# A change to a kernel

A Trainium2 kernel in raw Bass. Each change is traced through the code before it is run; then its result is given, and at the end why.

## The inputs

From the reference program:

~~~python
D_MODEL = 2048
BATCH = 1
SEQ = 512
DEPTH = 1
CONV_GROUPS = 8
CONV_WIDTH = D_MODEL // 2
CONV_K = 3
SGU_GROUPS = 8
SGU_WIDTH = D_MODEL // 2
SGU_GROUP_DIM = SGU_WIDTH // SGU_GROUPS
CHUNK = 128
N_BRANCH = 2
BRANCH_WIDTH = CONV_WIDTH
D_IN = 3 * CONV_WIDTH + 2 * SGU_WIDTH + N_BRANCH * D_MODEL
N_EXPERT_GROUPS = 4
EXPERTS_PER_GROUP = 8
N_EXPERTS = N_EXPERT_GROUPS * EXPERTS_PER_GROUP
TOP_K = 2
D_EXPERT = D_MODEL // 4
MOE_BLOCK = 128
EPS = 1e-6
kernel_name = "hybrid_conv_sgu_hmoe_block"
_drawn_inputs = setup_inputs
def setup_inputs(seed: int = 0) -> dict:
    key = jax.random.key(seed)
    ks = jax.random.split(key, 24)
    def nrm(k, shape, scale):
        return jax.random.normal(k, shape, jnp.float32) * scale
    d = D_MODEL
    return {
        "x": nrm(ks[0], (BATCH, SEQ, d), 1.0),
        "norm1_g": 1.0 + nrm(ks[1], (DEPTH, d), 0.02),
        "w_in": nrm(ks[2], (DEPTH, d, D_IN), d ** -0.5),
        "b_gate": nrm(ks[3], (DEPTH, N_BRANCH * d), 0.02),
        "conv_w": nrm(ks[4], (DEPTH, CONV_K, CONV_WIDTH), CONV_K ** -0.5),
        "ln_v_g": 1.0 + nrm(ks[5], (DEPTH, SGU_WIDTH), 0.02),
        "ln_v_b": nrm(ks[6], (DEPTH, SGU_WIDTH), 0.02),
        "sgu_w": nrm(ks[7], (DEPTH, SGU_GROUPS, CHUNK, CHUNK), CHUNK ** -0.5),
        "sgu_b": 1.0 + nrm(ks[8], (DEPTH, SGU_GROUPS, CHUNK), 0.02),
        "w_branch": nrm(ks[9], (DEPTH, N_BRANCH, BRANCH_WIDTH, d), BRANCH_WIDTH ** -0.5),
        "w_out": nrm(ks[10], (DEPTH, d, d), d ** -0.5),
        "norm2_g": 1.0 + nrm(ks[11], (DEPTH, d), 0.02),
        "router_g": nrm(ks[12], (DEPTH, d, N_EXPERT_GROUPS), d ** -0.5),
        "router_g_b": nrm(ks[13], (DEPTH, N_EXPERT_GROUPS), 0.01),
        "router_e": nrm(ks[14], (DEPTH, d, N_EXPERTS), d ** -0.5),
        "router_e_b": nrm(ks[15], (DEPTH, N_EXPERTS), 0.01),
        "w_gate": nrm(ks[16], (DEPTH, N_EXPERTS, d, D_EXPERT), d ** -0.5),
        "w_up": nrm(ks[17], (DEPTH, N_EXPERTS, d, D_EXPERT), d ** -0.5),
        "w_down": nrm(ks[18], (DEPTH, N_EXPERTS, D_EXPERT, d), D_EXPERT ** -0.5),
        "final_g": 1.0 + nrm(ks[19], (d,), 0.02),
    }
def setup_inputs(seed=0):
    import zlib
    import numpy as np
    out = dict(_drawn_inputs(seed))
    spreads = {}
    factors = {'b_gate': 3.573,
     'ln_v_g': 18.981,
     'ln_v_b': 21.524,
     'sgu_b': 14.431,
     'router_g_b': 17.749,
     'router_e_b': 22.021,
     'final_g': 8.479,
     'norm2_g': 4.738}
    for name, (base, spread) in spreads.items():
        noise = np.random.default_rng([zlib.crc32(name.encode()), seed]).standard_normal(out[name].shape)
        drawn = base * np.exp(spread * noise) if base else spread * noise
        out[name] = __import__('jax').numpy.asarray(drawn.astype(out[name].dtype))
    for name, factor in factors.items():
        out[name] = (out[name] * factor).astype(out[name].dtype)
    return out
~~~

## The kernel

This version passes the check below. Parts that the changes do not touch are left out, as marked.

~~~python
from contextlib import ExitStack
import concourse.bass as bass
from concourse import mybir
P = 128
F32 = mybir.dt.float32
F32R = mybir.dt.float32r
BF16 = mybir.dt.bfloat16
I32 = mybir.dt.int32
ALU = mybir.AluOpType
ACT = mybir.ActivationFunctionType
AX = mybir.AxisListType.X
EPS = 1e-6
CB = 512
CK = 2
RAW_SLOTS = 4
SPLIT_SLOTS = 2
EK = 4
CAP = 64
MAX_OVER = 16
RING = 8
def hybrid_block(nc, x, norm1_g, mixer_w, b_gate, conv_w, ln_v_g, ln_v_b, sgu_w, sgu_b,
                 norm2_g, router_w, router_b, expert_w, final_g, consts, out):
    _, N, D = x.shape
    W = ln_v_g.shape[1]
    G = sgu_w.shape[1]
    KT, NT, WT = D // P, N // P, W // P
    KC, WC = KT // CK, WT // CK
    DB, WB = D // CB, W // CB
    MB = CB // P
    assert NT == 4 and MB == 4 and sgu_w.shape[2] == P
    EG = 4
    E = router_w.shape[2] - EG
    EPG = E // EG
    PAIRS = E // 2
    assert CAP + (P // E) * 2 * CAP >= N and 2 * N // (CAP + 1) < MAX_OVER
    KX = D // (EK * P)
    DX = D // CB
# ... lines 38 to 40 left out
    x_v = x[0].rearrange("(m p) d -> p m d", p=P)
# ... lines 42 to 45 left out
    Q_MERGE = Q_U + WB * KC
    Q_OUT = Q_MERGE + DB * 2 * (KC + WC)
    Q_END = Q_OUT + DB * KC
    with ExitStack() as ctx:
        def sb(name, shape, dt=F32):
            return ctx.enter_context(nc.sbuf_tensor(name, shape, dt))
        def sem(name):
            return ctx.enter_context(nc.semaphore(name))
        const = sb("const", [P, consts.shape[1]])
        ident, wide = const[:, 0:P], const[:, P:5 * P]
        iota_c = const[:, 5 * P:5 * P + CAP]
        iota_u = const[:, 5 * P + CAP:5 * P + CAP + MAX_OVER]
        desc_g = const[:, 5 * P + CAP + MAX_OVER:5 * P + CAP + MAX_OVER + EG]
        desc_e = const[:, 5 * P + CAP + MAX_OVER + EG:5 * P + CAP + MAX_OVER + EG + EPG]
        constb = sb("constb", [P, 4, P], BF16)
        before, ones, cand_e, cand_r = (constb[:, k] for k in range(4))
        pos = sb("pos", [P, NT, E])
        w32 = sb("w32", [P, NT, E])
        pc, wc = sb("pc", [P, NT, 2]), sb("wc", [P, NT, 2])
        wsl = sb("wsl", [P, 1])
        over_n, over_e = sb("over_n", [1, 1], I32), sb("over_e", [1, MAX_OVER], I32)
# ... lines 67 to 73 stand in the diff
        bnst = sb("bnst", [P, NT, 2, 6])
        bnag = sb("bnag", [P, NT, 2])
        BASE = 24544
        assert nc.sbuf_base <= BASE, nc.sbuf_base
        def at(name, shape, dt, kib):
            return nc.alloc_sbuf_tensor_at(name, shape, dt, offset=BASE + int(kib * 1024))
        xh, xl = at("xh", [P, KT, N], F32R, 0), at("xl", [P, KT, N], F32R, 32)
        mh, ml = at("mh", [P, KT, N], F32R, 0), at("ml", [P, KT, N], F32R, 32)
        yah, yal = at("yah", [P, WT, N], F32R, 64), at("yal", [P, WT, N], F32R, 80)
        ybh, ybl = at("ybh", [P, WT, N], F32R, 96), at("ybl", [P, WT, N], F32R, 112)
        xnat = at("xnat", [P, NT, D], F32, 64)
        g1bc = at("g1bc", [P, D], F32, 96)
        wsraw = at("wsraw", [P, G, P], F32, 104)
        cbuf = at("cbuf", [P, MB, N], F32, 96)
        xc = at("xc", [P, MB, N + 2], F32, 104)
        lng, lnb = at("lng", [P, W], F32, 116), at("lnb", [P, W], F32, 120)
        h = at("h", [P, NT, D], F32, 64)
        v = at("v", [P, NT, W], F32, 128)
        wst = at("wst", [P, G, P], F32, 144)
        sgub = at("sgub", [P, G, P], F32, 148)
        mx = at("mx", [P, MB, N], F32, 152)
        mrg = at("mrg", [P, KT, N], F32, 128)
        raw = at("raw", [P, RAW_SLOTS, CK, CB], F32, 160)
        wh = at("wh", [P, SPLIT_SLOTS, CK, CB], F32R, 176)
        wl = at("wl", [P, SPLIT_SLOTS, CK, CB], F32R, 184)
        sg = at("sg", [P, MB, N], F32, 192)
        ring = [at(f"ring{s}", [P, EK, CB], F32, 96 + 8 * s) for s in range(RING)]
        xn = at("xn", [P, NT, D], F32, 160)
        g2bc = at("g2bc", [P, D], F32, 56)
        xb = at("xb", [P, 3, NT, D], BF16, 0)
        xt = at("xt", [P, 2, KT, P], F32, 48)
        xg = [at("xg0", [P, KT, P], F32, 48), at("xg1", [P, KT, P], F32, 184)]
        hh, sl = at("hh", [P, CB], F32, 56), at("sl", [P, CB], F32, 58)
        ht = at("ht", [P, EK, P], F32, 60)
        selb = at("selb", [P, NT, P], BF16, 62)
        self_ = at("self_", [P, NT, P], F32, 160)
        selt = at("selt", [P, NT, P], F32R, 162)
        yh, yl = at("yh", [P, 2, CB], F32R, 164), at("yl", [P, 2, CB], F32R, 168)
        fgbc = at("fgbc", [P, D], F32, 176)
        place = [192 * 1024]
        def rt(name, shape, dt=F32):
            t = nc.alloc_sbuf_tensor_at(name, shape, dt, offset=BASE + place[0])
            n = 4 if dt == F32 else 2
            for k in shape[1:]:
# ... lines 118 to 131 left out
        m32b = rt("m32b", [P, NT, E], BF16)
        msum = rt("msum", [P, E])
        m128 = rt("m128", [P, E, P // E], BF16)
# ... lines 135 to 138 left out
        unit_ohb = rt("unit_ohb", [P, MAX_OVER], BF16)
        over_nf = rt("over_nf", [P, 1])
        ps = ctx.enter_context(nc.psum_tensor("ps", [P, 8, CB], F32))
        x_in = [sem(f"x_in{m}") for m in range(NT)]
        g1_in = sem("g1_in")
        ws_in = sem("ws_in")
        small_in = sem("small_in")
# ... lines 146 to 151 stand in the diff
        hi_done, lo_done, pe_chunk = sem("hi_done"), sem("lo_done"), sem("pe_chunk")
        set_free = [sem("set_free0"), sem("set_free1")]
        v_gelu, v_ready = sem("v_gelu"), sem("v_ready")
        pad_zero = sem("pad_zero")
        ya_ready, yb_ready = sem("ya_ready"), sem("yb_ready")
        mixed_done, u_ready, u_used = sem("mixed_done"), sem("u_ready"), sem("u_used")
# ... lines 158 to 165 stand in the diff
            sem(n) for n in ("mask_ready", "rank_done", "active_ready", "prefix_done", "unit_ready", "table_done",
                             "table_ready"))
        ring_in = [sem(f"ring_in{s}") for s in range(RING)]
        sel_ready, gat_done, xg_done, seltr_done, selt_done = (
            sem(n) for n in ("sel_ready", "gat_done", "xg_done", "seltr_done", "selt_done"))
        used, silu_done, h_done, htr_done, ht_ready = (
            sem(n) for n in ("used", "silu_done", "h_done", "htr_done", "ht_ready"))
        yh_done, y_split, cb_done, add_done, moe_done = (
            sem(n) for n in ("yh_done", "y_split", "cb_done", "add_done", "moe_done"))
        out_ready = sem("out_ready")
        dve_step = sem("dve_step")
        stored = sem("stored")
        CREDITS = ((set_free[0], 1), (set_free[1], 1), (u_used, 1), (mrg_sum, 1), (sg_ready, 1), (h_ready[0], 1),
                   (h_ready[1], 1), (xg_done, 2), (y_split, 2), (add_done, NT), (cb_done, 5), (h_done, 1))
# ... lines 180 to 182 left out
        def _(sp):
            for m in range(NT):
                sp.dma_start(xnat[:, m], x_v[:, m]).then_inc(x_in[m], 16)
                if m == 0:
                    sp.dma_start(g1bc[:], norm1_g.partition_broadcast(P).rearrange("p o d -> p (o d)")).then_inc(g1_in, 16)
            def chunk(q, s):
                sp.dma_start(raw[:, s], mixer_w[bass.ds(q, 1)].rearrange("o p f -> (o p) f")).then_inc(raw_in[s], 16)
            for s in range(RAW_SLOTS):
                chunk(s, s)
            with sp.Fori(1, Q_OUT // RAW_SLOTS) as i:
# ... lines 193 to 200 stand in the diff
                    chunk(i * RAW_SLOTS + s, s)
            def expert_chunk(q, s):
# ... lines 203 to 210 stand in the diff
                for c in (2 * (i - lead), 2 * (i - lead) + 1):
                    expert_chunk((c % 2) * LX + c // 2, c)
            with sp.Fori(tail, Q_END // RAW_SLOTS) as i:
                out_chunks(i)
            sp.wait_ge(pe_chunk, Q_END)
            sp.dma_start(g2bc[:], norm2_g.partition_broadcast(P).rearrange("p o d -> p (o d)")).then_inc(g2_in, 16)
            def unit_chunks(u, first, last, expert):
                for c in range(first, last):
                    sp.wait_ge(used, u * USED + (c // 2 - RING // 2 + 1))
                    expert_chunk(expert(c % 2) * LX + c // 2, c % RING)
            with sp.Fori(0, PAIRS - 1) as u:
                unit_chunks(u, RING, 2 * LX, lambda ab: u * 2 + ab)
                unit_chunks(u + 1, 0, RING, lambda ab: u * 2 + (2 + ab))
            for c in range(RING, 2 * LX):
                sp.wait_ge(used, (PAIRS - 1) * USED + c // 2 - RING // 2 + 1)
                expert_chunk((E - 2 + c % 2) * LX + c // 2, c % RING)
            sp.wait_ge(sel_ready, 1)
            sp.dma_start(fgbc[:], final_g.partition_broadcast(P).rearrange("p o d -> p (o d)")).then_inc(fg_in, 16)
            sp.wait_ge(table_ready, 1)
            n_over = sp.value_load(over_n[0:1, 0:1], min_val=0, max_val=MAX_OVER - 1)
            with sp.Fori(0, MAX_OVER - 1) as i:
                with sp.If(i < n_over):
                    e = sp.value_load(over_e[0:1, bass.ds(i, 1)], min_val=0, max_val=E - 1)
                    for l in range(LX):
                        sp.wait_ge(used, (i + PAIRS) * USED + (l - RING // 2 + 1))
                        expert_chunk(e * LX + l, 2 * l % RING)
            for m in range(NT):
                sp.wait_ge(out_ready, m + 1)
                sp.dma_start(out_v[:, m], h[:, m]).then_inc(stored, 16)
            sp.wait_ge(stored, 16 * NT)
        @block.gpsimd
        def _(pool):
            pool.wait_ge(ws_in, 16)
            nc.gpsimd.affine_select(out=wsraw[:], in_=wsraw[:], compare_op=ALU.is_ge, fill=0.0, base=0,
                                    pattern=[[0, G], [-1, P]], channel_multiplier=1).then_inc(ws_masked, 1)
            with pool.Fori(0, Q_END // RAW_SLOTS) as i:
                for c in range(RAW_SLOTS):
                    pool.wait_ge(hi_done, i * RAW_SLOTS + c + 1)
# ... lines 249 to 280 stand in the diff
                else:
                    use = q // RAW_SLOTS + c // RAW_SLOTS + 1
                act.wait_ge(raw_in[c % RAW_SLOTS], use * 16)
                if not isinstance(q, int) or q + c >= SPLIT_SLOTS:
                    act.wait_ge(pe_chunk, q + c - SPLIT_SLOTS + 1)
                nc.scalar.activation(wh[:, c % SPLIT_SLOTS], raw[:, c % RAW_SLOTS], ACT.Copy).then_inc(hi_done, 1)
            def hi_at(i, q0, per, c):
# ... lines 288 to 294 stand in the diff
                    hi(Q_V + i * KC, 2 + c)
                for m in range(MB):
# ... lines 297 to 303 stand in the diff
            with act.Fori(0, WB) as i:
                for c in range(KC):
                    hi_at(i, Q_U, KC, 2 + c)
                act.wait_ge(pe_chunk, i * KC + Q_U + KC)
                act.wait_ge(u_used, i + 1)
                for m in range(MB):
                    nc.scalar.activation(sg[:, m], ps[:, m], ACT.Gelu_apprx_tanh).then_inc(u_ready, 1)
            with act.Fori(0, DB) as i:
                for r in range(2):
# ... lines 313 to 315 left out
                    act.wait_ge(pe_chunk, i * 2 * (KC + WC) + (Q_MERGE + q + KC))
# ... lines 317 to 321 left out
                    for m in range(MB):
                        nc.scalar.activation(sg[:, m], ps[:, m], ACT.Sigmoid,
                                             bias=bgate[:, bass.ds(i * MB + r * KT + m, 1)]).then_inc(sg_ready, 1)
                    for c in range(WC):
                        hi_at(i, Q_MERGE, 2 * (KC + WC), q + KC + 2 + c)
            with act.Fori(0, DB - 1) as i:
                for c in range(KC):
# ... lines 329 to 345 stand in the diff
                for kc in range(KT // 4):
                    t = m * (KT // 4) + kc
                    act.wait_ge(xt_done, t + 1)
                    if m >= 2:
# ... lines 350 to 357 stand in the diff
            nc.scalar.activation(eexp[:], esh[:], ACT.Exp).then_inc(eexp_ready, 1)
            def gathered(u, p):
                for kc in range(KT // 4):
                    act.wait_ge(gat_done, u * (KT // 4) + (kc + 1))
                    nc.scalar.activation(xg[p][:, 4 * kc:4 * kc + 4], ps[:, 6 + kc % 2].rearrange("p (k n) -> p k n", k=4),
                                         ACT.Copy).then_inc(xg_done, 1)
# ... lines 364 to 367 left out
            def high_y(u):
                for c in range(DX):
                    act.wait_ge(used, u * USED + (2 * KX + c + 1))
                    act.wait_ge(cb_done, u * 4 * NT + (NT * c - NT + 5 if c else 1))
                    nc.scalar.activation(yh[:, c % 2], ps[:, 2 + c % 2], ACT.Copy).then_inc(yh_done, 1)
# ... lines 373 to 382 left out
            first_products(PAIRS - 2)
            gathered(PAIRS - 1, 1)
            silu(PAIRS - 2)
            high_y(PAIRS - 2)
            silu(PAIRS - 1)
            high_y(PAIRS - 1)
            act.wait_ge(table_ready, 1)
            n_over = act.value_load(over_n[0:1, 0:1], min_val=0, max_val=MAX_OVER - 1)
            with act.Fori(0, MAX_OVER - 1) as i:
                with act.If(i < n_over):
# ... lines 393 to 399 stand in the diff
            for t in range(NT * KT // 4):
                m, kc = t // (KT // 4), t % (KT // 4)
                pe.wait_ge(xn_ready, m + 1)
                if t >= 4:
                    pe.wait_ge(tr_lo, t - 3)
                for j in range(4):
                    k = 4 * kc + j
                    last = nc.tensor.transpose(ps[:, 4 + t % 4, j * P:(j + 1) * P], xnat[:, m, k * P:(k + 1) * P], ident)
                last.then_inc(tr_done, 1)
            pe.wait_ge(ws_masked, 1)
            pe.wait_ge(sq_done, NT)
# ... lines 411 to 414 left out
            pe.wait_ge(tr_lo, NT * KT // 4)
            def channel_block(ah, al, kts, base, q):
                for c in range(kts // CK):
# ... lines 418 to 427 left out
                    last.then_inc(pe_chunk, 1)
            def token_block(ah, al, base, q, ready=None):
                for c in range(KC):
# ... lines 431 to 442 left out
                    last.then_inc(pe_chunk, 1)
# ... lines 444 to 477 left out
            with pe.Fori(0, DB // 2) as i:
                for s in range(2):
                    if s == 0:
                        pe.wait_ge(sg_ready, 2 * MB * DB + 1)
                    else:
                        pe.wait_ge(set_free[1], 2 * WB + 2 * DB + 1)
                    pe.wait_ge(h_ready[s], i * NT + 1)
                    token_block(mh, ml, 4 * s, i * 2 * KC + (Q_OUT + s * KC), ready=m_ready)
            for m in range(NT):
                for kc in range(KT // 4):
                    t = m * (KT // 4) + kc
                    pe.wait_ge(xn2_ready, m + 1)
                    if t >= 4:
                        pe.wait_ge(xt_ready, t - 3)
                    else:
                        pe.wait_ge(h_ready[1], NT * (DB // 2) + 1)
                    for j in range(4):
                        k = 4 * kc + j
# ... lines 496 to 502 stand in the diff
                    last = nc.tensor.matmul(ps[:, m, 0:EG + E], xt[:, m % 2, k], rw[:, k], start=(k == 0), stop=(k == KT - 1))
                last.then_inc(logit_done, 1)
            pe.wait_ge(constb_ready, 1)
            pe.wait_ge(mask_ready, 1)
            pe.wait_ge(xt_ready, NT * KT // 4)
            for n in range(NT):
                for b in range(n + 1):
                    nc.tensor.matmul(ps[:, 4, n * E:(n + 1) * E], before if b == n else ones, m32b[:, b],
# ... lines 511 to 520 left out
            def gather(u, first, last_kc):
                for kc in range(first, last_kc):
                    pe.wait_ge(sel_ready, u + 1)
                    pe.wait_ge(xg_done, u * (KT // 4) + (kc + 1))
# ... lines 525 to 531 left out
            def added(u):
                pe.wait_ge(add_done, u * (DX * NT) + NT)
# ... lines 534 to 543 left out
            def gate_up(u, p, l, pair=True):
# ... lines 545 to 547 left out
                kc = l // 2
# ... lines 549 to 565 left out
            def down(u, c, pair=True):
# ... lines 567 to 570 left out
                pe.wait_ge(y_split, u * DX + (c + 1))
# ... lines 572 to 580 left out
            def combine(u, c):
                pe.wait_ge(y_split, u * DX + (c + 3))
                for n in range(NT):
                    pe.wait_ge(add_done, u * (DX * NT) + (c * NT + n + 1))
                    nc.tensor.matmul(ps[:, 4 + n], selt[:, n], yh[:, c % 2], start=True, stop=False)
                    nc.tensor.matmul(ps[:, 4 + n], selt[:, n], yl[:, c % 2], start=False, stop=True).then_inc(cb_done, 1)
            def back(u, gathered, pair=True):
# ... lines 588 to 590 left out
                for c in range(1, DX):
                    down(u, c, pair)
                    combine(u, c - 1)
                combine(u, DX - 1)
            def pair_unit(u, p, more):
                gate_up(u, p, 0)
                turn_selection(u)
                gate_up(u, p, 1)
                for l in range(2, 2 * KX):
                    gate_up(u, p, l)
                    if more and l < 2 + KT // 4:
                        pe.wait_ge(selt_done, u + 1)
# ... lines 603 to 611 stand in the diff
                for p in range(2):
                    pair_unit(w * 2 + p, p, more=True)
            pair_unit(PAIRS - 2, 0, more=True)
            pair_unit(PAIRS - 1, 1, more=False)
            n_over = pe.value_load(over_n[0:1, 0:1], min_val=0, max_val=MAX_OVER - 1)
            with pe.Fori(0, MAX_OVER - 1) as i:
                with pe.If(i < n_over):
                    u = i + PAIRS
                    added(u)
                    gather(u, 0, KT // 4)
                    turn_selection(u)
                    for l in range(2 * KX):
                        gate_up(u, 0, l, pair=False)
                    turn_hidden(u)
                    back(u, u + 1, pair=False)
        @block.vector
# ... lines 628 to 660 stand in the diff
            for m in range(NT):
                dve.wait_ge(v_gelu, NT * (WB - 1) + m + 1)
                for b in range(WB):
                    last = nc.vector.bn_stats(bnst[:, m, b], v[:, m, b * CB:(b + 1) * CB])
# ... lines 665 to 671 stand in the diff
                link(nc.vector.tensor_tensor(v[:, m], v[:, m], lng[:], ALU.mult))
                nc.vector.tensor_tensor(v[:, m], v[:, m], lnb[:], ALU.add).then_inc(v_ready, 1)
            nc.vector.memset(xc[:, :, 0:2], 0.0).then_inc(pad_zero, 1)
            def chain_in(i, per, base):
                local = [0]
                def chain(ins):
                    local[0] += 1
                    ins.then_inc(dve_step, 1)
                    dve.wait_ge(dve_step, i * per + (base + local[0]))
                return chain
            CONV_STEPS = 4
            with dve.Fori(0, WB) as i:
                chain = chain_in(i, CONV_STEPS, step[0])
                q = i * 3 * KC + Q_CONV
                dve.wait_ge(pe_chunk, q + KC)
# ... lines 687 to 690 left out
                dve.wait_ge(pe_chunk, q + 2 * KC)
# ... lines 692 to 705 left out
                dve.wait_ge(pe_chunk, q + 3 * KC)
# ... lines 707 to 716 left out
            SGU_STEPS = 1
            with dve.Fori(0, WB) as i:
                chain = chain_in(i, SGU_STEPS, step[0])
# ... lines 720 to 727 left out
                nc.vector.tensor_tensor(mx[:], mx[:], sg[:], ALU.mult).then_inc(u_used, 1)
# ... lines 729 to 735 left out
            def merge(i, r):
                mine = bass.ds(i * MB, MB)
                dve.wait_ge(pe_chunk, i * 2 * (KC + WC) + (Q_MERGE + (r + 1) * (KC + WC)))
                dve.wait_ge(sg_ready, i * 2 * MB + (MB * (r + 1) + 1))
                if r == 0:
                    nc.vector.tensor_tensor(mrg[:, mine], ps[:, 4:8], sg[:], ALU.mult).then_inc(set_free[1], 1)
                else:
                    nc.vector.tensor_tensor(sg[:], ps[:, 4:8], sg[:], ALU.mult).then_inc(set_free[1], 1)
                    dve.wait_ge(set_free[1], i * 2 + (2 * WB + 3))
                    nc.vector.tensor_tensor(mrg[:, mine], mrg[:, mine], sg[:], ALU.add).then_inc(mrg_sum, 1)
                    dve.wait_ge(mrg_sum, i + 2)
            def split_merged(first, last):
                for k in range(first, last):
                    link(nc.vector.tensor_copy(mh[:, k], mrg[:, k]))
                    nc.vector.tensor_tensor(ml[:, k], mrg[:, k], mh[:, k].bitcast(F32), ALU.subtract).then_inc(m_ready, 1)
            with dve.Fori(0, DB - 1) as i:
                for r in range(2):
                    merge(i, r)
            merge(DB - 1, 0)
            dve.wait_ge(pe_chunk, Q_OUT - WC)
# ... lines 756 to 781 stand in the diff
                last = nc.vector.tensor_tensor(lg[:, m], ps[:, m, 0:EG + E], rb[:], ALU.add)
            link(last)
            def wide_n(ap, k):
                return ap.to_broadcast([P, NT, k])
            def top(dst, code, best):
                link(nc.vector.tensor_reduce(best[:], code[:], AX, ALU.max))
                link(nc.vector.tensor_tensor(dst[:], code[:], wide_n(best[:], code.shape[2]), ALU.is_equal))
            gl = lg[:, :, 0:EG]
            link(nc.vector.tensor_reduce(gmax[:], gl, AX, ALU.max))
            nc.vector.tensor_tensor(gsh[:], gl, wide_n(gmax[:], EG), ALU.subtract).then_inc(gsh_ready, 1)
            dve.wait_ge(gsh_ready, 1)
            link(nc.vector.scalar_tensor_tensor(out=gcode[:], in0=gsh[:], scalar=0.0, in1=desc_g.unsqueeze(1).to_broadcast([P, NT, EG]),
                                                op0=ALU.is_ge, op1=ALU.mult))
# ... lines 795 to 799 left out
            nc.vector.tensor_tensor(esh[:], esel[:], wide_n(emax[:], EPG), ALU.subtract).then_inc(esh_ready, 1)
# ... lines 801 to 825 left out
            nc.vector.tensor_copy(m128[:], msum[:].unsqueeze(2).to_broadcast([P, E, P // E])).then_inc(mask_ready, 1)
# ... lines 827 to 842 left out
            def select(link_):
                link_(nc.vector.tensor_tensor(self_[:].rearrange("p n (h c) -> p n h c", h=2),
                                              iota_c.unsqueeze(1).unsqueeze(1).to_broadcast([P, NT, 2, CAP]),
                                              pc[:].unsqueeze(3).to_broadcast([P, NT, 2, CAP]), ALU.is_equal))
                nc.vector.tensor_copy(selb[:], self_[:]).then_inc(sel_ready, 1)
            def take_selection(u):
# ... lines 849 to 851 left out
                nc.vector.tensor_copy(wsl[CAP:], ps[CAP:, 7, 1:2]).then_inc(selt_done, 1)
            def hidden(u):
# ... lines 854 to 856 left out
                nc.vector.scalar_tensor_tensor(out=hh[:], in0=ps[:, 1], scalar=wsl[:], in1=sl[:], op0=ALU.mult,
                                               op1=ALU.mult).then_inc(h_done, 1)
# ... lines 859 to 861 left out
            def low_y(u, c):
                dve.wait_ge(yh_done, u * DX + (c + 1))
                nc.vector.tensor_tensor(yl[:, c % 2], ps[:, 2 + c % 2], yh[:, c % 2].bitcast(F32), ALU.subtract
                                        ).then_inc(y_split, 1)
            def add(u, c):
                for n in range(NT):
                    dve.wait_ge(cb_done, u * (DX * NT) + (c * NT + n + 6))
                    hs = h[:, n, c * CB:(c + 1) * CB]
                    nc.vector.tensor_tensor(hs, hs, ps[:, 4 + n], ALU.add).then_inc(add_done, 1)
            def back(u):
                hidden(u)
                take_hidden(u)
                low_y(u, 0)
                for c in range(1, DX):
                    low_y(u, c)
                    add(u, c - 1)
                add(u, DX - 1)
            nc.vector.tensor_copy(pc[:], pos[:, :, 0:2])
            link(nc.vector.tensor_copy(wc[:], w32[:, :, 0:2]))
            select(link)
            SEL_STEPS = 2
            with dve.Fori(0, PAIRS - 1) as u:
                chain = chain_in(u, SEL_STEPS, step[0])
                take_selection(u)
                nc.vector.tensor_copy(pc[:], pos[:, :, bass.ds(u * 2 + 2, 2)])
                chain(nc.vector.tensor_copy(wc[:], w32[:, :, bass.ds(u * 2 + 2, 2)]))
# ... lines 888 to 930 stand in the diff
    import numpy as np
    D, W = w_in.shape[0], w_branch.shape[1]
    blocks = []
    for i in range(W // CB):
        blocks.append((w_in, 4 * W + i * CB))
    for i in range(W // CB):
        blocks += [(w_in, b * W + i * CB) for b in (0, 2, 1)]
    for i in range(W // CB):
        blocks.append((w_in, 3 * W + i * CB))
    for i in range(D // CB):
        for r in range(w_branch.shape[0]):
            blocks += [(w_in, 5 * W + r * D + i * CB), (w_branch[r], i * CB)]
    for i in range(D // CB):
# ... lines 944 to 952 left out
def expert_stream(w_gate, w_up, w_down):
    import numpy as np
    E, D, F = w_gate.shape
    KC, DC = D // (EK * P), D // CB
# ... lines 957 to 971 left out
def kernel(x, norm1_g, w_in, b_gate, conv_w, ln_v_g, ln_v_b, sgu_w, sgu_b, w_branch, w_out,
# ... lines 973 to 978 left out
    D = x.shape[2]
# ... lines 980 to 1003 left out
~~~

## The check

Each version is built for the chip and then run in the instruction-level simulator with its race detector on. The run must end, and the outputs must be finite and agree with the reference within bounds. A version can fail by a data race, a semaphore race, a deadlock, NaN or inf, wrong values, a read of memory that it has not written, or a refusal by the build. The simulator fills memory that was never written with NaN and refuses most reads of bytes that still belong to an earlier tile.

## Change 1, to the kernel above

~~~diff
--- before.py
+++ after.py
@@ -67,7 +67,8 @@
         over_r = sb("over_r", [P, MAX_OVER])
         bgate = sb("bgate", [P, 2 * KT])
         convw = sb("convw", [P, 3, WT])
-        sumsq = sb("sumsq", [P, NT])
+        sumsq, sumsq2 = sb("sumsq", [P, NT]), sb("sumsq2", [P, NT])
+        warm = sb("warm", [P, 4])
         rstd = sb("rstd", [P, NT])
         var = sb("var", [P, NT])
         rvar = sb("rvar", [P, NT])
@@ -146,6 +147,7 @@
         h_in = sem("h_in")
         raw_in = [sem(f"raw_in{s}") for s in range(RAW_SLOTS)]
         const_in, router_in, constb_ready = sem("const_in"), sem("router_in"), sem("constb_ready")
+        warm_ready = sem("warm_ready")
         sq_done, rvar_ready, root_done, xn_ready = sem("sq_done"), sem("rvar_ready"), sem("root_done"), sem("xn_ready")
         tr_done, tr_hi, tr_lo = sem("tr_done"), sem("tr_hi"), sem("tr_lo")
         ws_masked, wst_tr, wst_ready = sem("ws_masked"), sem("wst_tr"), sem("wst_ready")
@@ -158,8 +160,8 @@
         sg_ready, mrg_sum = sem("sg_ready"), sem("mrg_sum")
         m_ready, h_ready = sem("m_ready"), [sem("h_ready0"), sem("h_ready1")]
         g2_in, fg_in = sem("g2_in"), sem("fg_in")
-        xn2_ready, xb0_ready, xt_done, xt_ready, xb1_ready, xr_done = (
-            sem(n) for n in ("xn2_ready", "xb0_ready", "xt_done", "xt_ready", "xb1_ready", "xr_done"))
+        xn2_ready, xb0_ready, xt_done, xt_ready, xb1_ready, xb2_ready, xr_done = (
+            sem(n) for n in ("xn2_ready", "xb0_ready", "xt_done", "xt_ready", "xb1_ready", "xb2_ready", "xr_done"))
         logit_done, gsh_ready, gexp_ready, esh_ready, eexp_ready = (
             sem(n) for n in ("logit_done", "gsh_ready", "gexp_ready", "esh_ready", "eexp_ready"))
         mask_ready, rank_done, active_ready, prefix_done, unit_ready, table_done, table_ready = (
@@ -193,8 +195,6 @@
                 for s in range(RAW_SLOTS):
                     sp.wait_ge(lo_done, i * RAW_SLOTS + (s - RAW_SLOTS + 1))
                     chunk(i * RAW_SLOTS + s, s)
-            sp.wait_ge(pe_chunk, Q_OUT)
-            sp.dma_start(h[:], x_v).then_inc(h_in, 16)
             def out_chunks(i):
                 for s in range(RAW_SLOTS):
                     sp.wait_ge(lo_done, i * RAW_SLOTS + (s - RAW_SLOTS + 1))
@@ -203,8 +203,12 @@
                 sp.dma_start(ring[s][:].rearrange("p j n -> p (j n)"),
                              expert_w[bass.ds(q, 1)].rearrange("o p f -> (o p) f")).then_inc(ring_in[s], 16)
             lead, tail = Q_OUT // RAW_SLOTS + 2, Q_END // RAW_SLOTS - 2
-            with sp.Fori(Q_OUT // RAW_SLOTS, lead) as i:
-                out_chunks(i)
+            out_chunks(Q_OUT // RAW_SLOTS)
+            sp.wait_ge(pe_chunk, Q_OUT)
+            for m in range(NT):
+                sp.dma_start(h[:, m], x_v[:, m]).then_inc(h_in, 16)
+                if m == NT // 2 - 1:
+                    out_chunks(Q_OUT // RAW_SLOTS + 1)
             sp.wait_ge(m_ready, KT)
             for i in range(lead, tail):
                 out_chunks(i)
@@ -249,32 +253,29 @@
                     s = c % SPLIT_SLOTS
                     nc.gpsimd.tensor_tensor(wl[:, s], raw[:, c], wh[:, s].bitcast(F32), ALU.subtract).then_inc(lo_done, 1)
             for m in range(NT):
-                pool.wait_ge(xn2_ready, m + 1)
-                nc.gpsimd.tensor_copy(xb[:, 0, m], xn[:, m]).then_inc(xb0_ready, 1)
+                pool.wait_ge(xb1_ready, m + 1)
+                nc.gpsimd.tensor_tensor(xb[:, 2, m], xn[:, m], xb[:, 1, m], ALU.subtract).then_inc(xb2_ready, 1)
         @block.scalar
         def _(act):
             act.dma_start(const[:], consts).then_inc(const_in, 16)
             act.dma_start(wsraw[:], sgu_w[0].rearrange("g t s -> t g s")).then_inc(ws_in, 16)
-            act.dma_start(bgate[:], b_gate).then_inc(small_in, 16)
-            act.dma_start(convw[:], conv_w).then_inc(small_in, 16)
-            act.dma_start(lng[:], ln_v_g.partition_broadcast(P).rearrange("p o d -> p (o d)")).then_inc(small_in, 16)
-            act.dma_start(lnb[:], ln_v_b.partition_broadcast(P).rearrange("p o d -> p (o d)")).then_inc(small_in, 16)
-            act.dma_start(sgub[:], sgu_b.partition_broadcast(P).rearrange("p o g t -> p (o g) t")).then_inc(small_in, 16)
-            def root(n):
+            def preload(func, k):
+                act.wait_ge(warm_ready, 1)
+                nc.scalar.activation(warm[:, k:k + 1], warm[:, 0:1], func)
+            def square(m, cols, acc, n):
+                if n > 1:
+                    act.wait_ge(sq_done, n - 1)
+                nc.scalar.activation(ps[:, 0:4].rearrange("p a b -> p (a b)")[:, 0:cols.shape[1]], cols, ACT.Square,
+                                     accum_out=acc[:, m:m + 1]).then_inc(sq_done, 1)
+            def root(m, n):
                 act.wait_ge(rvar_ready, n)
-                nc.scalar.activation(rstd[:], rvar[:], ACT.Sqrt).then_inc(root_done, 1)
-            for m in range(NT):
-                act.wait_ge(x_in[m], 16)
-                if m >= 1:
-                    act.wait_ge(sq_done, m)
-                nc.scalar.activation(ps[:, 0:4].rearrange("p a b -> p (a b)"), xnat[:, m], ACT.Square,
-                                     accum_out=sumsq[:, m:m + 1]).then_inc(sq_done, 1)
-            root(1)
-            for t in range(NT * KT // 4):
-                m, kc = t // (KT // 4), t % (KT // 4)
-                act.wait_ge(tr_done, t + 1)
-                nc.scalar.activation(xh[:, 4 * kc:4 * kc + 4, m * P:(m + 1) * P],
-                                     ps[:, 4 + t % 4].rearrange("p (k n) -> p k n", k=4), ACT.Copy).then_inc(tr_hi, 1)
+                nc.scalar.activation(rstd[:, m], rvar[:, m], ACT.Sqrt).then_inc(root_done, 1)
+            def turned(m):
+                for kc in range(KT // 4):
+                    t = m * (KT // 4) + kc
+                    act.wait_ge(tr_done, t + 1)
+                    nc.scalar.activation(xh[:, 4 * kc:4 * kc + 4, m * P:(m + 1) * P],
+                                         ps[:, 4 + t % 4].rearrange("p (k n) -> p k n", k=4), ACT.Copy).then_inc(tr_hi, 1)
             def hi(q, c):
                 if isinstance(q, int):
                     use = (q + c) // RAW_SLOTS + 1
@@ -288,7 +289,21 @@
                 act.wait_ge(raw_in[c % RAW_SLOTS], i * (16 * per // RAW_SLOTS) + 16 * ((q0 + c) // RAW_SLOTS + 1))
                 act.wait_ge(pe_chunk, i * per + (q0 + c - SPLIT_SLOTS + 1))
                 nc.scalar.activation(wh[:, c % SPLIT_SLOTS], raw[:, c % RAW_SLOTS], ACT.Copy).then_inc(hi_done, 1)
+            preload(ACT.Sqrt, 1)
+            for m in range(NT):
+                act.wait_ge(x_in[m], 16)
+                square(m, xnat[:, m], sumsq, m + 1)
+                root(slice(m, m + 1), m + 1)
+                if m == NT - 1:
+                    act.dma_start(bgate[:], b_gate).then_inc(small_in, 16)
+                    act.dma_start(convw[:], conv_w).then_inc(small_in, 16)
+                    act.dma_start(lng[:], ln_v_g.partition_broadcast(P).rearrange("p o d -> p (o d)")).then_inc(small_in, 16)
+                    act.dma_start(lnb[:], ln_v_b.partition_broadcast(P).rearrange("p o d -> p (o d)")).then_inc(small_in, 16)
+                    act.dma_start(sgub[:], sgu_b.partition_broadcast(P).rearrange("p o g t -> p (o g) t")).then_inc(small_in, 16)
+                if m >= 1:
+                    turned(m - 1)
             hi(0, 0)
+            turned(NT - 1)
             hi(0, 1)
             for i in range(WB):
                 for c in range(KC):
@@ -297,7 +312,7 @@
                     act.wait_ge(pe_chunk, Q_V + (i + 1) * KC)
                     nc.scalar.activation(v[:, m, i * CB:(i + 1) * CB], ps[:, 4 * i + m], ACT.Gelu_apprx_tanh
                                          ).then_inc(v_gelu, 1)
-            root(2)
+            root(slice(0, NT), NT + 1)
             with act.Fori(0, WB) as i:
                 for c in range(3 * KC):
                     hi_at(i, Q_CONV, 3 * KC, 2 + c)
@@ -329,17 +344,16 @@
                     hi_at(i, Q_OUT, KC, 2 + c)
             for c in range(2, KC):
                 hi(Q_OUT + (DB - 1) * KC, c)
-            def squares(free, n):
-                for m in range(NT):
-                    free(m)
-                    nc.scalar.activation(ps[:, 0:4].rearrange("p a b -> p (a b)"), h[:, m], ACT.Square,
-                                         accum_out=sumsq[:, m:m + 1]).then_inc(sq_done, 1)
-                    act.wait_ge(sq_done, n * NT + m + 1)
-                root(n + 2)
-            def mixer_ready(m):
-                act.wait_ge(h_ready[0], NT * DB // 2 + 1)
+            preload(ACT.Sqrt, 2)
+            for m in range(NT):
+                act.wait_ge(h_ready[1], NT * (DB // 2 - 1) + 1)
+                act.wait_ge(h_ready[0], NT * (DB // 2) + 1)
+                square(m, h[:, m, 0:D - CB], sumsq, NT + m + 1)
+            for m in range(NT):
                 act.wait_ge(h_ready[1], NT * (DB // 2 - 1) + m + 2)
-            squares(mixer_ready, 1)
+                square(m, h[:, m, D - CB:D], sumsq2, 2 * NT + m + 1)
+            for m in range(NT):
+                root(slice(m, m + 1), NT + 1 + m + 1)
             act.dma_start(rw[:], router_w).then_inc(router_in, 16)
             act.dma_start(rb[:], router_b.partition_broadcast(P).rearrange("p o d -> p (o d)")).then_inc(router_in, 16)
             for m in range(NT):
@@ -350,8 +364,8 @@
                         act.wait_ge(logit_done, m - 1)
                     nc.scalar.activation(xt[:, m % 2, 4 * kc:4 * kc + 4], ps[:, 4 + t % 4].rearrange("p (k n) -> p k n", k=4),
                                          ACT.Copy).then_inc(xt_ready, 1)
-                act.wait_ge(xr_done, 2 * m + 1)
-                nc.scalar.activation(xb[:, 1, m], xn[:, m], ACT.Copy).then_inc(xb1_ready, 1)
+                nc.scalar.activation(xb[:, 0, m], xn[:, m], ACT.Copy).then_inc(xb0_ready, 1)
+            preload(ACT.Exp, 3)
             act.wait_ge(gsh_ready, 1)
             nc.scalar.activation(gexp[:], gsh[:], ACT.Exp).then_inc(gexp_ready, 1)
             act.wait_ge(esh_ready, 1)
@@ -393,7 +407,10 @@
                     gathered(i + PAIRS, 0)
                     silu(i + PAIRS)
                     high_y(i + PAIRS)
-            squares(lambda m: act.wait_ge(moe_done, 1), 2)
+            act.wait_ge(moe_done, 1)
+            for m in range(NT):
+                square(m, h[:, m], sumsq, 3 * NT + m + 1)
+                root(slice(m, m + 1), 2 * NT + 1 + m + 1)
         @block.tensor
         def _(pe):
             pe.wait_ge(const_in, 16)
@@ -496,7 +513,7 @@
                         last = nc.tensor.transpose(ps[:, 4 + t % 4, j * P:(j + 1) * P], xn[:, m, k * P:(k + 1) * P], ident)
                     last.then_inc(xt_done, 1)
                 pe.wait_ge(router_in, 32)
-                pe.wait_ge(sq_done, 2 * NT)
+                pe.wait_ge(sq_done, 3 * NT)
                 for k in range(KT):
                     if k % 4 == 0:
                         pe.wait_ge(xt_ready, m * (KT // 4) + k // 4 + 1)
@@ -603,9 +620,9 @@
                         gather(u + 1, l - 2, l - 1)
                 turn_hidden(u)
                 back(u, u + 2 if more else u + 1)
-            pe.wait_ge(xr_done, 2 * NT)
             pe.wait_ge(xb0_ready, NT)
             pe.wait_ge(xb1_ready, NT)
+            pe.wait_ge(xb2_ready, NT)
             pe.wait_ge(table_ready, 1)
             gather(0, 0, KT // 4)
             with pe.Fori(0, PAIRS // 2 - 1) as w:
@@ -628,33 +645,41 @@
         def _(dve):
             for s, credit in CREDITS:
                 dve.sem_inc(s, credit)
+            nc.vector.memset(warm[:], 1.0).then_inc(warm_ready, 1)
             step = [0]
             def link(ins):
                 step[0] += 1
                 ins.then_inc(dve_step, 1)
                 dve.wait_ge(dve_step, step[0])
-            def finish_root(n):
-                nc.vector.reciprocal(rvar[:], var[:]).then_inc(rvar_ready, 1)
+            def finish_root(m, n, link=link):
+                nc.vector.reciprocal(rvar[:, m], var[:, m]).then_inc(rvar_ready, 1)
                 dve.wait_ge(root_done, n)
-                link(nc.vector.tensor_tensor(rvar[:], rstd[:], rstd[:], ALU.mult))
-                link(nc.vector.tensor_tensor(rvar[:], rvar[:], var[:], ALU.mult))
-                link(nc.vector.tensor_scalar(rvar[:], rvar[:], -0.5, 1.5, ALU.mult, ALU.add))
-                link(nc.vector.tensor_tensor(rstd[:], rstd[:], rvar[:], ALU.mult))
+                link(nc.vector.tensor_tensor(rvar[:, m], rstd[:, m], rstd[:, m], ALU.mult))
+                link(nc.vector.tensor_tensor(rvar[:, m], rvar[:, m], var[:, m], ALU.mult))
+                link(nc.vector.tensor_scalar(rvar[:, m], rvar[:, m], -0.5, 1.5, ALU.mult, ALU.add))
+                link(nc.vector.tensor_tensor(rstd[:, m], rstd[:, m], rvar[:, m], ALU.mult))
+            def norm(m, squares_done, n, link=link):
+                m = slice(m, m + 1)
+                dve.wait_ge(sq_done, squares_done)
+                link(nc.vector.tensor_scalar(var[:, m], sumsq[:, m], 1.0 / D, EPS, ALU.mult, ALU.add))
+                finish_root(m, n, link)
+            def turned_low(m):
+                for kc in range(KT // 4):
+                    t = m * (KT // 4) + kc
+                    dve.wait_ge(tr_hi, t + 1)
+                    dst = slice(4 * kc, 4 * kc + 4), slice(m * P, (m + 1) * P)
+                    nc.vector.tensor_tensor(xl[:, dst[0], dst[1]], ps[:, 4 + t % 4].rearrange("p (k n) -> p k n", k=4),
+                                            xh[:, dst[0], dst[1]].bitcast(F32), ALU.subtract).then_inc(tr_lo, 1)
             dve.wait_ge(const_in, 16)
             nc.vector.tensor_copy(constb[:].rearrange("p a b -> p (a b)"), wide).then_inc(constb_ready, 1)
-            dve.wait_ge(sq_done, NT)
-            link(nc.vector.tensor_scalar(var[:], sumsq[:], 1.0 / D, EPS, ALU.mult, ALU.add))
-            finish_root(1)
-            dve.wait_ge(g1_in, 16)
-            for m in range(NT):
+            for m in range(NT):
+                norm(m, m + 1, m + 1)
+                dve.wait_ge(g1_in, 16)
                 nc.vector.scalar_tensor_tensor(out=xnat[:, m], in0=xnat[:, m], scalar=rstd[:, m:m + 1], in1=g1bc[:],
                                                op0=ALU.mult, op1=ALU.mult).then_inc(xn_ready, 1)
-            for t in range(NT * KT // 4):
-                m, kc = t // (KT // 4), t % (KT // 4)
-                dve.wait_ge(tr_hi, t + 1)
-                dst = slice(4 * kc, 4 * kc + 4), slice(m * P, (m + 1) * P)
-                nc.vector.tensor_tensor(xl[:, dst[0], dst[1]], ps[:, 4 + t % 4].rearrange("p (k n) -> p k n", k=4),
-                                        xh[:, dst[0], dst[1]].bitcast(F32), ALU.subtract).then_inc(tr_lo, 1)
+                if m >= 1:
+                    turned_low(m - 1)
+            turned_low(NT - 1)
             dve.wait_ge(wst_tr, 1)
             nc.vector.tensor_copy(wst[:].rearrange("p g t -> p (g t)"), ps[:, 0:2].rearrange("p a b -> p (a b)")
                                   ).then_inc(wst_ready, 1)
@@ -665,7 +690,7 @@
                 link(last)
                 link(nc.vector.bn_aggr(bnag[:, m], bnst[:, m].rearrange("p a b -> p (a b)")))
             link(nc.vector.tensor_scalar(var[:], bnag[:, :, 1:2].rearrange("p m o -> p (m o)"), EPS, None, ALU.add))
-            finish_root(2)
+            finish_root(slice(0, NT), NT + 1)
             dve.wait_ge(small_in, 16 * N_SMALL)
             for m in range(NT):
                 link(nc.vector.tensor_scalar(v[:, m], v[:, m], bnag[:, m, 0:1], rstd[:, m:m + 1], ALU.subtract, ALU.mult))
@@ -756,26 +781,26 @@
             split_merged(0, KT - MB)
             merge(DB - 1, 1)
             split_merged(KT - MB, KT)
-            dve.wait_ge(h_in, 16)
+            dve.wait_ge(h_in, 16 * NT)
             with dve.Fori(0, DB // 2) as i:
                 for s in range(2):
                     dve.wait_ge(pe_chunk, i * 2 * KC + (Q_OUT + (s + 1) * KC))
                     for m in range(NT):
                         hs = h[:, m, bass.ds(i * 2 * CB + s * CB, CB)]
                         nc.vector.tensor_tensor(hs, hs, ps[:, 4 * s + m], ALU.add).then_inc(h_ready[s], 1)
-            dve.wait_ge(sq_done, 2 * NT)
-            link(nc.vector.tensor_scalar(var[:], sumsq[:], 1.0 / D, EPS, ALU.mult, ALU.add))
-            finish_root(3)
             dve.wait_ge(g2_in, 16)
             for m in range(NT):
+                dve.wait_ge(sq_done, 2 * NT + m + 1)
+                link(nc.vector.tensor_tensor(sumsq[:, m:m + 1], sumsq[:, m:m + 1], sumsq2[:, m:m + 1], ALU.add))
+                norm(m, 2 * NT + m + 1, NT + 1 + m + 1)
                 nc.vector.scalar_tensor_tensor(out=xn[:, m], in0=h[:, m], scalar=rstd[:, m:m + 1], in1=g2bc[:],
                                                op0=ALU.mult, op1=ALU.mult).then_inc(xn2_ready, 1)
             for m in range(NT):
                 dve.wait_ge(xb0_ready, m + 1)
                 dve.wait_ge(xt_done, (m + 1) * (KT // 4))
                 nc.vector.tensor_tensor(xn[:, m], xn[:, m], xb[:, 0, m], ALU.subtract).then_inc(xr_done, 1)
-                dve.wait_ge(xb1_ready, m + 1)
-                nc.vector.tensor_tensor(xb[:, 2, m], xn[:, m], xb[:, 1, m], ALU.subtract).then_inc(xr_done, 1)
+                dve.wait_ge(xr_done, m + 1)
+                nc.vector.tensor_copy(xb[:, 1, m], xn[:, m]).then_inc(xb1_ready, 1)
             dve.wait_ge(router_in, 32)
             dve.wait_ge(logit_done, NT)
             for m in range(NT):
@@ -888,43 +913,37 @@
                 select(chain)
                 back(u)
             step[0] += (PAIRS - 1) * SEL_STEPS
+            def select_over(i, chain):
+                e = dve.value_load(over_e[0:1, bass.ds(i, 1)], min_val=0, max_val=E - 1)
+                for n in range(NT):
+                    nc.vector.tensor_scalar(wc[:, n], w32[:, n, bass.ds(e, 1)].to_broadcast([P, 2]), 0.0, None, ALU.add)
+                    last = nc.vector.tensor_scalar(pc[:, n, 0:1], pos[:, n, bass.ds(e, 1)],
+                                                   over_r[:, bass.ds(i, 1)], None, ALU.subtract)
+                chain(last)
+                chain(nc.vector.tensor_scalar(pc[:, :, 1:2], pc[:, :, 0:1], -float(CAP), None, ALU.add))
+                select(chain)
             take_selection(PAIRS - 1)
+            select_over(0, link)
             back(PAIRS - 1)
-            dve.wait_ge(add_done, PAIRS * DX * NT + NT)
             n_over = dve.value_load(over_n[0:1, 0:1], min_val=0, max_val=MAX_OVER - 1)
             OVER_STEPS = 3
             with dve.Fori(0, MAX_OVER - 1) as i:
                 with dve.If(i < n_over):
                     u = i + PAIRS
-                    chain = chain_in(i, OVER_STEPS, step[0])
-                    e = dve.value_load(over_e[0:1, bass.ds(i, 1)], min_val=0, max_val=E - 1)
-                    for n in range(NT):
-                        nc.vector.tensor_scalar(wc[:, n], w32[:, n, bass.ds(e, 1)].to_broadcast([P, 2]), 0.0, None, ALU.add)
-                        last = nc.vector.tensor_scalar(pc[:, n, 0:1], pos[:, n, bass.ds(e, 1)],
-                                                       over_r[:, bass.ds(i, 1)], None, ALU.subtract)
-                    chain(last)
-                    chain(nc.vector.tensor_scalar(pc[:, :, 1:2], pc[:, :, 0:1], -float(CAP), None, ALU.add))
-                    select(chain)
                     take_selection(u)
+                    select_over(i + 1, chain_in(i, OVER_STEPS, step[0]))
                     back(u)
             dve.wait_ge(add_done, n_over * (DX * NT) + (PAIRS * DX * NT + NT))
             nc.vector.memset(prefix[:], 0.0).then_inc(moe_done, 1)
             step_end = sem("step_end")
-            dve.wait_ge(sq_done, 3 * NT)
-            nc.vector.tensor_scalar(var[:], sumsq[:], 1.0 / D, EPS, ALU.mult, ALU.add).then_inc(step_end, 1)
-            dve.wait_ge(step_end, 1)
-            nc.vector.reciprocal(rvar[:], var[:]).then_inc(rvar_ready, 1)
-            dve.wait_ge(root_done, 4)
-            nc.vector.tensor_tensor(rvar[:], rstd[:], rstd[:], ALU.mult).then_inc(step_end, 1)
-            dve.wait_ge(step_end, 2)
-            nc.vector.tensor_tensor(rvar[:], rvar[:], var[:], ALU.mult).then_inc(step_end, 1)
-            dve.wait_ge(step_end, 3)
-            nc.vector.tensor_scalar(rvar[:], rvar[:], -0.5, 1.5, ALU.mult, ALU.add).then_inc(step_end, 1)
-            dve.wait_ge(step_end, 4)
-            nc.vector.tensor_tensor(rstd[:], rstd[:], rvar[:], ALU.mult).then_inc(step_end, 1)
-            dve.wait_ge(step_end, 5)
             dve.wait_ge(fg_in, 16)
-            for m in range(NT):
+            end_steps = [0]
+            def end_link(ins):
+                end_steps[0] += 1
+                ins.then_inc(step_end, 1)
+                dve.wait_ge(step_end, end_steps[0])
+            for m in range(NT):
+                norm(m, 3 * NT + m + 1, 2 * NT + 1 + m + 1, end_link)
                 nc.vector.scalar_tensor_tensor(out=h[:, m], in0=h[:, m], scalar=rstd[:, m:m + 1], in1=fgbc[:],
                                                op0=ALU.mult, op1=ALU.mult).then_inc(out_ready, 1)
 def mixer_stream(w_in, w_branch, w_out):
~~~

### Trace

1. Hunks in order.
- Buffers: `sumsq2` [P,4] and `warm` [P,4] are added. Semaphores `warm_ready` and `xb2_ready` are added.
- SP: `h` is loaded by four DMAs on `h_in`, interleaved with `out_chunks`.
- Pool: it now computes `xb[:, 2, m]` from `xn` and `xb[:, 1, m]`, instead of `xb[:, 0, m]`.
- ACT: small loads move later. The first norm becomes per token tile. `preload` is added. The second norm's squares split into 1536 + 512 columns. `xb[:, 0, m]` moves here and `act.wait_ge(xr_done, 2 * m + 1)` disappears.
- PE: waits become `sq_done, 3 * NT` and `xb2_ready`.
- DVE: per-tile `norm`, `turned_low`, `xb[:, 1, m]`, `select_over` moved ahead of `back`, and a per-tile final norm.

2. Space. The named `sb` buffers total about 2928 + 1024 + 1024 + 64 + 72 + 64 + 224 + 64 + 224 = 5688 bytes. The change adds 32. The starting base is not printed. With the 16 KiB DMA scratch the page on SBUF names, the sum is about 22.1 KB against 24544, so `assert nc.sbuf_base <= BASE` most likely holds.

3. Does the SP reordering hang or overwrite? `h` (64 to 96 KiB) lies on `yah`/`yal`, and `sp.wait_ge(pe_chunk, Q_OUT)` still precedes the first `h` DMA. `out_chunks(Q_OUT // 4 + 1)` waits for `lo_done` up to Q_OUT + 4. Those chunks need `m_ready` and `h_ready[0] >= 1`, which the credit gives, and nothing from `h`. Chunk numbers run Q_OUT/4, +1, then `lead` = +2. DVE waits for `16 * NT` = 64, the full total of four DMAs, so partial increments cannot satisfy it.

4. First norm, by hand.
- m=0: ACT increments `sq_done` to 1. DVE makes `rvar_ready` 1, ACT makes `root_done` 1, DVE scales and makes `xn_ready` 1.
- m=1: the same with 2. ACT then runs `turned(0)` on t=0..3, and DVE runs `turned_low(0)`.
- m=2: root 3 needs DVE past `turned_low(0)`, which needs `tr_hi` 4, already given.
- m=3: root 4 needs `tr_hi` 8, given by `turned(1)` at ACT's m=2.

PE at t=4 needs `tr_lo` 1. There is no cycle. Squares use banks 0-3 and transposes banks 4-7. PE's use of banks 0-1 for `wst` follows `sq_done, NT`. DVE's `reciprocal` reads `var` after its link.

5. Second norm counts. `h_ready[0]` ends at 1 + 8 = 9, which equals `NT * (DB // 2) + 1`. `h_ready[1]` is 5 after i=0, equal to `NT * (DB // 2 - 1) + 1`. So columns 0..1535 are final before the first squares. The last 512 wait for 6 + m, the m-th add of the last block. Squares write banks 0-2 while PE may fill banks 4-7. `sq_done` reaches 12, and PE's logits wait for 12. `rvar_ready` goes 4, 5 (LN), 6..9, and the final norm waits 10..13; ACT and DVE formulas agree. `sumsq2` is written by ACT before DVE's add through `2 * NT + m + 1`.

6. What did the removed ACT wait order? Addresses first: `xt` is [P, 2, 16, 128] F32 at 48 KiB, so `xt[:, 0]` is 48 to 56 and `xt[:, 1]` is 56 to 64. `g2bc` is [P, 2048] F32 at 56, so it covers 56 to 64. The two share bytes exactly. DVE reads `g2bc` in `scalar_tensor_tensor(out=xn[:, m], ... in1=g2bc[:])` for m=0..3.

In the old code ACT, at the end of m=0, waited for `xr_done` 1. DVE gives that after all four scalings in its queue, so `xt[:, 1]` was written after the last read of `g2bc`.

7. Does anything replace that order? ACT issues `root` for m=0..3 first; the last waits `rvar_ready` 9, the reciprocal of tile 3. In DVE's queue this is behind the scalings of tiles 0..2, but before four linked steps and the scaling of tile 3. So tile 3's scaling is still outstanding.

ACT then does t=0..3 into `xt[:, 0]`, the `xb[:, 0, 0]` copy, and t=4 into `xt[:, 1]` after `act.wait_ge(xt_done, 5)`. PE reaches that count with `xn2_ready` 2, `xt_ready` 1, and for tile 0's logits `router_in`, `sq_done` 12 and `xt_ready` 4. None depends on `xn2_ready` 4. The extra guard `if m >= 2` does not apply at m=1. So ACT's write of `xt[:, 1]` and DVE's read of `g2bc` for tile 3 are unordered: a write-after-read race in SBUF. If the write comes first, the norm scale is corrupt as well.

8. Pool's new reader of `xn`: who overwrites `xn` (160 to 192)? Pool reads `xn[:, m]` in the `xb[:, 2, m]` subtraction after `xb1_ready`. DVE's `select` writes `self_` at 160 KiB, on `xn[:, 0]`. Earlier DVE made that subtraction itself, in its own queue. Now the only wait on `xb2_ready` is PE's, which stands after its routing matmuls and before `gather(0, ...)`. DVE's first `select` precedes any gather result, and `xb2_ready` is a new name, so no left-out line can wait on it.

SP's `fgbc` load at 176 follows only `sel_ready` 1 and lies on `xn[:, 2]`. Both are unordered against Pool's reads. The engines page makes Pool an independent queue, so its lateness is not bounded by DVE's order. The long routing stretch makes an actual clash less likely there, yet no edge orders it.

9. `xb[:, 0]`: ACT reads `xn[:, m]` after `xt_done`, which follows `xn2_ready`; DVE's subtraction waits for `xb0_ready` and for `xt_done`. That closes. `xb[:, 1]` is read by Pool after `xb1_ready`. All operands are SBUF, legal for Pool.

10. `select_over(0, link)` overwrites `wc`, `pc`, `self_` and `selb` after `take_selection(PAIRS - 1)`, as the pair loop does. For i it prepares i + 1, at most index 15, inside `over_e`'s 16. Whether unused entries are in range depends on left-out lines.

11. Weighing. Counts, banks and progress hold on the printed lines. Two ordering edges were lost: step 7 (`xt[:, 1]` over `g2bc`) comes first in program time, with step 8 (`self_` and `fgbc` over `xn`) after it. Both lack an ordering edge on every schedule, so the race detector is expected to report a data race. Wrong values are only a possible consequence.

Verdict before the run: it fails with a data race (chance of passing: 6 in 100).

### Result

The version failed with a data race.

~~~text
RaceCondition: Single-core race (core 0)
WRITE(xt_85) without proper synchronization with prior op READ(g2bc_83) which is DVE instruction #236, but this WRITE is only synchronized with DVE instructions through #231.
Prior Instruction I-7541 : DVE TensorScalarPtr wait:S[dve_step]>=91 out=[dt.float32@xn_82_set+6144:[[8192, 128], [1, 2048]]] in=[dt.float32@h_64_set+6144:[[8192, 128], [1, 2048]], dt.float32@rstd_set+3:[[4, 128], [1, 1]], dt.float32@g2bc_83_set:[[2048, 128], [1, 2048]]] op0=AluOpType.mult reverse0=False op1=AluOpType.mult reverse1=False apply_transpose=False is_tensor_scalar_addr=False is_scalar_tensor_tensor=True is_tensor_tensor_scan=False negate_second_output=False  update:S[xn2_ready]++1
Current Instruction I-1458 : ACT Activation wait:S[xt_done]>=5 out=[dt.float32@xt_85_set+2048:[[4096, 128], [1, 512]]] in=[dt.float32@ps_set+2048:[[4096, 128], [1, 512]], 0, 1, 0] func=ActivationFunctionType.Copy  update:S[xt_ready]++1
~~~

## Trying a fix

Step 7 found this: `xt_85` under `xt_done>=5` is `xt[:, 1]`; DVE #236 is tile 3's read of `g2bc_83`, five past reciprocal #231. ACT must wait for `xn2_ready` 4. Step 8's Pool reads need `xb2_ready` before DVE's first `select`, which also covers SP's `fgbc` load.

~~~diff
--- before.py
+++ after.py
@@ -360,4 +360,6 @@
                 for kc in range(KT // 4):
                     t = m * (KT // 4) + kc
+                    if t == KT // 4:
+                        act.wait_ge(xn2_ready, NT)
                     act.wait_ge(xt_done, t + 1)
                     if m >= 2:
@@ -904,4 +906,5 @@
             nc.vector.tensor_copy(pc[:], pos[:, :, 0:2])
             link(nc.vector.tensor_copy(wc[:], w32[:, :, 0:2]))
+            dve.wait_ge(xb2_ready, NT)
             select(link)
             SEL_STEPS = 2
~~~

All four scalings then precede `xt[:, 1]`, and all four Pool subtractions precede `self_` and, through `sel_ready`, `fgbc`. Neither wait closes a cycle: ACT has issued every root by then, and DVE has given `xb1_ready` four times. No space or count changes. The remaining risk is `select_over` reading an unused `over_e` entry, whose value rests on left-out lines, or another lost edge there. A pass is likely. Chance of passing: 82 in 100.

The patched version passed the check.

The run confirms the two waits together; no run tested `dve.wait_ge(xb2_ready, NT)` alone, and the patched version was not run on a chip. The patch cures the race. It gives up the overlap of ACT's `t = 4` copy with tile 3's scaling, and `select` may now wait for Pool. Holding PE's transposes at `t = 4` on `xn2_ready` `NT` would also serve for the first race.

## Why change 1 failed

Bytes shared by two engines need an edge from the last read to the next write. The message shows the rule at work, and the Trainium skill, in "Trainium Architecture — The Big Picture", calls unsynchronised access by independent engines to the same memory a real hazard.

Before the change `act.wait_ge(xr_done, 2 * m + 1)` supplied the edge for `xt[:, 1]`; for `xn`, DVE's own `link` waits behind that subtraction did. On a chip an early write would corrupt tile 3's scale; not run.

The trace in hindsight. Step 7 decided it. One claim is false: step 8, repeated in step 11, says that SP's `fgbc` load follows only `sel_ready` 1 and is unordered against Pool's reads of `xn`. In SP's queue that load also stands behind every `sp.wait_ge(used, ...)` of the pair units. Those counts likely rise, on left-out lines, only as PE consumes expert chunks, after `pe.wait_ge(xb2_ready, NT)`. If so, that load was already ordered, the try's new wait on DVE was not needed for it, and of the two overwrites in step 8 only `self_` over `xn` lacked an edge.

Recounted: the 5688 bytes, `h_ready` 9 and 5 with 6 + m, `sq_done` 12, `rvar_ready` 6 to 9 and 10 to 13, and the `xt` and `g2bc` addresses all hold. Step 2 rested on an unprinted base; the simulated run shows the build accepted it. Step 8's `self_` fault was not reported by the failing run; the patched version orders it with `dve.wait_ge(xb2_ready, NT)`. Step 10 left unused `over_e` entries to unseen lines; the passing run met no fault there.

To carry over. When work moves to another engine, or a wait is removed, an order that the old engine's own waits or that wait supplied may be lost. List the later writes on any engine, DMAs included, to bytes that are still being read, through any name, and check that an edge still leads from the last read to each such write.
